# A change to a kernel

A Trainium2 kernel in raw Bass. Each change is traced through the code before it is run; then its result is given, and at the end why.

## The inputs

From the reference program:

~~~python
D_MODEL = 1024
BATCH = 1
SEQ = 512
DEPTH = 2
N_META = 16
N_MIXERS = 3
CHUNK = 64
LEAD_PAD = (-N_META) % CHUNK
RMS_EPS = 1e-6
D_FF = 4 * D_MODEL
GDN_QK_HEADS = 8
GDN_V_HEADS = 16
GDN_HEAD_DIM = 128
GDN_CONV = 4
GDN_QK_DIM = GDN_QK_HEADS * GDN_HEAD_DIM
GDN_V_DIM = GDN_V_HEADS * GDN_HEAD_DIM
GDN_CONV_DIM = 2 * GDN_QK_DIM + GDN_V_DIM
GDN_IN = GDN_CONV_DIM + GDN_V_DIM + 2 * GDN_V_HEADS
MLSTM_HEADS = 8
MLSTM_QK_DIM = D_MODEL // 2
MLSTM_V_DIM = D_MODEL
MLSTM_DQK = MLSTM_QK_DIM // MLSTM_HEADS
MLSTM_DV = MLSTM_V_DIM // MLSTM_HEADS
MLSTM_IN = 2 * MLSTM_QK_DIM + 2 * MLSTM_V_DIM + 2 * MLSTM_HEADS
GATE_SOFTCAP = 15.0
MLA_HEADS = 16
MLA_NOPE = 64
MLA_ROPE = 32
MLA_QK = MLA_NOPE + MLA_ROPE
MLA_V = 64
MLA_Q_RANK = 384
MLA_KV_RANK = 256
MLA_IN = MLA_Q_RANK + MLA_KV_RANK + MLA_ROPE
ROPE_THETA = 10000.0
Q_BLOCK = 128
N_GDN_LAYERS = len(range(0, DEPTH, N_MIXERS))
N_MLSTM_LAYERS = len(range(1, DEPTH, N_MIXERS))
DEPTH_2 = 1
CTX_LEN = 256
def setup_inputs(seed=0):
    out = dict(first_inputs(seed))
    for name, value in second_inputs(seed + 1).items():
        if name != "x":
            out[name + "_2"] = value
    return out
def setup_inputs(seed=0):
    import zlib
    import numpy as np
    out = dict(_drawn_inputs(seed))
    spreads = {}
    factors = {'gdn_norm': 3.801,
     'mlstm_norm': 8.0,
     'ctx_2': 5.472,
     'c_ctx_2': 8.0,
     'b_mod_2': 3.922,
     'norm1_g_2': 8.0,
     'norm2_g_2': 22.69,
     'ret_log_rate_2': 32.576,
     'ret_gn_g_2': 25.42,
     'q_norm_g_2': 8.0,
     'k_norm_g_2': 8.0,
     'final_norm_g_2': 7.536}
    for name, (base, spread) in spreads.items():
        noise = np.random.default_rng([zlib.crc32(name.encode()), seed]).standard_normal(out[name].shape)
        drawn = base * np.exp(spread * noise) if base else spread * noise
        out[name] = jnp.asarray(drawn.astype(out[name].dtype))
    for name, factor in factors.items():
        out[name] = (out[name] * factor).astype(out[name].dtype)
    return out
~~~

## The kernel

This version passes the check below. Parts that the changes do not touch are left out, as marked.

~~~python
from contextlib import ExitStack
import numpy as np
import concourse.bass as bass
from concourse import mybir
F32 = mybir.dt.float32
F32R = mybir.dt.float32r
U32 = mybir.dt.uint32
ALU = mybir.AluOpType
ACT = mybir.ActivationFunctionType
P = 128
D = 1024
KT = D // P
N_META, SEQ, CTX = 16, 512, 256
T = N_META + SEQ
EPS = 1e-6
# ... lines 16 to 20 left out
BLK = 16
# ... lines 22 to 24 left out
X_ROWS = 8 * N_BLK
# ... lines 26 to 28 left out
MH, MDK = 8, 64
GATE_CAP = 15.0
RH = 4
AH, AKV, AHD = 8, 2, 64
KEYS = SEQ + CTX
HB_COLS = 256
# ... lines 35 to 38 left out
HB_GDN_OUT = HB_GDN_IN + N_GDN_IN
N_Z = 8
HB_MLP0 = HB_GDN_OUT + 2 * N_Z
ONE_RAW, ONE_RAW_END = HB_GDN_OUT, HB_GDN_OUT + N_Z + 2
# ... lines 43 to 46 left out
HB_MLP1 = HB_MLS_OUT + 4
HB_B2_IN = HB_MLP1 + 32
N_B2_IN = 2816 // HB_COLS
HB_B2_OUT = HB_B2_IN + N_B2_IN
# ... lines 51 to 56 stand in the diff
for _name, _n in [("attn_norm0", 8), ("attn_norm1", 8), ("ffn_norm0", 8), ("ffn_norm1", 8), ("conv", 128),
                  ("gdn_norm", 1), ("mls_norm", 8), ("a_log", 1), ("dt_bias", 1), ("gate_bias", 1),
                  ("norm1_g", 8), ("norm2_g", 8), ("final_g", 8), ("ret_gn", 4), ("qk_norm", 6),
                  ("b_mod", 48), ("ret_rate", 8), ("l2_gain", 16)]:
    _param(_name, _n)
N_PARAMS = sum(w for _, w in PARAMS.values())
# ... lines 63 to 67 left out
SB_CONST = SB_H + KT * T * 4
CONST_BYTES = 5376
SB_XA = SB_CONST + CONST_BYTES
X_BYTES = KT * T * 4
SB_XB = SB_XA + 2 * X_BYTES
SB_G = SB_XB + 2 * X_BYTES
SB_END = 229368
class HalfBlock:
    def __init__(self, first, i=0, step=0):
        assert step % 2 == 0
        self.index = first + i * step if step else first
        self.turn = first // 2 + i * (step // 2) if step else first // 2
        self.slot = first % 2
        self.first, self.fixed = first, step == 0
        self.raw_slot = 1 if self.fixed and ONE_RAW <= first < ONE_RAW_END else self.slot
    def after(self, n):
        out = HalfBlock(self.first + n)
        if not self.fixed:
            out.index, out.turn = self.index + n, self.turn - self.first // 2 + (self.first + n) // 2
            out.fixed = False
        return out
    def exists(self):
        return not self.fixed or self.first < N_HB
def build_program(nc, A, out):
    with ExitStack() as ctx:
        sems = {}
        def S(name):
            if name not in sems:
                sems[name] = ctx.enter_context(nc.semaphore(name))
            return sems[name]
# ... lines 98 to 100 left out
        class Region:
            def __init__(self, start, end):
                self.next, self.end = start, end
            def take(self, name, shape, dt=F32):
                t = at(name, shape, self.next, dt)
                self.next += -(-int(np.prod(shape[1:])) * 4 // 32) * 32
                assert self.next <= self.end, (name, self.next - self.end)
                return t
# ... lines 109 to 113 left out
        ident = con.take("ident", [P, P])
# ... lines 115 to 119 left out
        head_stat = con.take("head_stat", [P, 96])
        head_one = con.take("head_one", [P, 16], F32R)
        head_st = [head_one[:, 8 * c:8 * c + 8] for c in range(2)]
        xa_hi = at("xa_hi", [P, KT, T], SB_XA, F32R)
        xa_lo = at("xa_lo", [P, KT, T], SB_XA + X_BYTES, F32R)
        xb_hi = at("xb_hi", [P, KT, T], SB_XB, F32R)
        xb_lo = at("xb_lo", [P, KT, T], SB_XB + X_BYTES, F32R)
        ps = ctx.enter_context(nc.psum_tensor("ps", [P, 8, 512], F32))
        def prm(name, i=None):
            a, n = PARAMS[name]
            return par[:, a:a + n] if i is None else par[:, a + i:a + i + 1]
        def prm_dyn(name, i):
            return par[:, bass.ds(i + PARAMS[name][0], 1)]
# ... lines 133 to 202 left out
        FULL = [(0, 0, T // 2), (1, T // 2, T // 2)]
        LATE = [(0, N_META, SEQ)]
        SH = (SEQ + 4) // 2
        SHIFTED = [(0, N_META - 4, SH), (1, N_META - 4 + SH, SH)]
        SHIFT_COLS = slice(N_META - 4, N_META)
        IN_ALL = (2 + 2 + 3 + 2 + 6) * 16
# ... lines 209 to 211 left out
        def pair(c, pieces):
            n = pieces[0][2]
            return ps[:, 2 * c:2 * c + len(pieces), 0:n]
# ... lines 215 to 220 left out
        def pe_hb(pe, hb, xhi, xlo, pieces, evac, tile, tiles=2, per_k=None, extra=None, at_=0, step=2, between=None, during=None, freed=None):
# ... lines 222 to 244 left out
        def act_split(act, hb):
            if not hb.exists():
                return
            act.wait_ge(S(f"w_raw{hb.slot}"), hb.turn * 16 + 16)
            if not (hb.fixed and hb.first < 2):
                act.wait_ge(S("tiles_done"), hb.index * 2 - 2)
            act.activation(whi[:, hb.slot], raw[:, hb.raw_slot], ACT.Copy).then_inc(S("w_hi"), 1)
        def dve_split(dve, hb):
            if not hb.exists():
                return
            dve.wait_ge(S("w_hi"), hb.index + 1)
            dve.tensor_tensor(wlo[:, hb.slot], raw[:, hb.raw_slot], whi[:, hb.slot].bitcast(F32),
                              ALU.subtract).then_inc(S("w_lo"), 1)
# ... lines 258 to 265 left out
        def pe_norm_sums(pe, turn, pieces, sq=n_sq, bank=7):
# ... lines 267 to 275 left out
        def pe_norm_rows(pe, turn, pieces, to=6):
# ... lines 277 to 282 left out
        def pe_norm(pe, turn, pieces, sq=n_sq, to=6):
            pe_norm_sums(pe, turn, pieces, sq, bank=4)
            pe_norm_rows(pe, turn, pieces, to)
        def pool_norm(pool, turn, pieces, sq=n_sq):
            for k in range(1, accumulated(turn) + 1):
                pool.wait_ge(S("norm_sq"), turn * KT + k + 1)
                if k > 1:
                    pool.wait_ge(S("norm_acc"), acc_before(turn) + k - 1)
                pool.tensor_tensor(flat(sq[:, 0], pieces), flat(sq[:, 0], pieces), flat(sq[:, k], pieces), ALU.add)\
                    .then_inc(S("norm_acc"), 1)
# ... lines 293 to 308 left out
        def act_norm(act, turn, use, y, pieces, dst=None, beside=None):
            hi = (dst or (xa_hi, xa_lo))[0]
# ... lines 311 to 329 left out
        def dve_norm(dve, turn, use, y_turn, src, pieces, gain, shift=None, dst=None, at_=6, split=None):
            hi, lo = dst or (xa_hi, xa_lo)
# ... lines 332 to 354 left out
        def pe_head_sums(pe, base, i, first, n, sq, buf, pieces, heads=1):
# ... lines 356 to 361 left out
        def pe_headnorm(pe, turn, base, n, sq, roots, pieces, heads=1, bufs=2, sums=True):
# ... lines 363 to 374 left out
            _, hi, lo = roots
# ... lines 376 to 385 left out
        def act_head_squares(act, base, n, src, first, sq, pieces, bufs=2):
            with act.Fori(0, n // bufs) as i:
                for c in range(bufs):
                    if bufs != n:
                        fixed_wait(act)
                        act.wait_ge(S("head_sums"), i * bufs + (base + c + 1 - bufs))
                    act.activation(flat(sq[:, c], pieces), flat(src[:, bass.ds(i * bufs + (first + c), 1)].rearrange("p a t -> p (a t)"), pieces),
                                   ACT.Square).then_inc(S("head_sq"), 1)
        def act_headnorm(act, turn, base, n, roots, pieces, heads=1):
            rows = n * heads
            act.wait_ge(S("head_rows"), turn + 1)
            for to in roots[:2]:
                act.activation(cols(to[0:rows], pieces), ps[0:rows, 6:6 + len(pieces), 0:pieces[0][2]], ACT.Sqrt).then_inc(S("head_rstd"), 1)
            with act.Fori(0, n // 2) as i:
                for c in range(2):
                    fixed_wait(act)
                    act.wait_ge(S("head_all"), i * 2 + (base + c + 1))
                    row = ident[0:rows, bass.ds(i * (2 * heads) + c * heads, heads)]
                    to = head_st[c][0:rows, 0:1]
                    if heads > 1:
                        to = hn_st[c][0:rows].rearrange("p (y t) -> p y t", y=heads)
                        row = row[:, :, None].to_broadcast([rows, heads, P // heads])
                    act.activation(to, row, ACT.Copy)\
                        .then_inc(S("head_st"), 1)
        def dve_headnorm(dve, turn, base, n, roots, src, first, pieces, mean, gain, heads=1, split=None):
            chunks, size = token_chunks(pieces)
            x = head_stat[0:size, 0:n * len(chunks) * heads]
            dve.wait_ge(S("head_sums"), base + n)
            dve.tensor_scalar(x, ps[0:size, 4, 0:n * len(chunks) * heads], mean, EPS, ALU.mult, ALU.add).then_inc(S("head_inv"), 1)
            dve.wait_ge(S("head_inv"), 2 * turn + 1)
            dve.reciprocal(x, x).then_inc(S("head_inv"), 1)
            if split:
                dve_split(dve, split)
            root_, hi, lo = (flat(x[0:n * heads], pieces) for x in roots)
            dve.wait_ge(S("head_rstd"), 2 * turn + 2)
            dve.tensor_tensor(lo, root_, hi.bitcast(F32), ALU.subtract).then_inc(S("head_lo"), 1)
            with dve.Fori(0, n // 2) as i:
                for c in range(2):
                    dve.wait_ge(S("head_all"), i * 2 + (base + c + 3))
                    x = cols(src[:, bass.ds(i * 2 + (first + c), 1)].rearrange("p a t -> p (a t)"), pieces)
                    dve.scalar_tensor_tensor(x, x, gain(i * 2 + c), ps[:, 4 + 2 * c:4 + 2 * c + len(pieces), 0:pieces[0][2]],
                                             ALU.mult, ALU.mult).then_inc(S("head_out"), 1)
# ... lines 428 to 444 left out
        def pe_two_layers(pe, base, first, groups, pieces, norm, peel=False, sums=None, squared=None, up=None):
            def group(i, hb, start=False):
                for j in range(4):
                    opening = dict(between=lambda: pe_norm_sums(pe, sums, pieces),
                                   during=((1, KT // 2), lambda: pe_norm_rows(pe, sums, pieces))) if start and j == 0 else {}
# ... lines 450 to 503 left out
        def dve_two_layers(dve, base, first, groups, pieces, scale=None, beside=None, rows=None, scaled=None, biased=False):
# ... lines 505 to 508 left out
            def group(i, hb, last=False):
# ... lines 510 to 538 left out
                for j in range(4):
                    dve_down(dve, "two_ev", hb.after(4 + j), j, pieces, scale, scaled=scaled if last else None,
                             split=not (last and j == 3 and scaled is None))
# ... lines 542 to 566 left out
        def pe_gdn_in(pe):
            pe.sem_inc(S("head_all"), 2)
# ... lines 569 to 575 left out
            pe_hb(pe, gdn_hb(0, 0), xa_hi, xa_lo, FULL, "conv_x", 0, between=lambda: pe_norm_sums(pe, 0, FULL),
                  during=((1, KT // 2), lambda: pe_norm_rows(pe, 0, FULL)))
# ... lines 578 to 621 left out
            dve.sem_inc(S("head_out"), 2)
            dve.wait_ge(S("head_sums"), 16)
            dve.tensor_scalar(x, ps[0:size, 4, 0:16 * len(chunks)], 1.0, EPS, ALU.mult, ALU.add).then_inc(S("head_inv"), 1)
            dve.wait_ge(S("head_inv"), 1)
            dve.reciprocal(x, x).then_inc(S("head_inv"), 1)
        def dve_l2_low(dve):
            root_, hi, lo = (x[0:16] for x in l2_roots)
            dve.wait_ge(S("head_rstd"), 2)
            dve.tensor_tensor(lo, root_, hi.bitcast(F32), ALU.subtract).then_inc(S("head_lo"), 1)
# ... lines 631 to 808 left out
        def pe_gdn(pe, join):
# ... lines 810 to 851 left out
            def half(t):
# ... lines 853 to 885 left out
                def freed(x):
# ... lines 887 to 972 left out
            for g, (hi, lo) in enumerate(((xa_hi, xa_lo), (xb_hi, xb_lo))):
                for j in range(4):
                    first = g == 0 and j == 0
                    pe_hb(pe, HalfBlock(HB_GDN_OUT + N_Z + 4 * g + j), hi, lo, FULL, "two_ev", 2 * KT + 8 * g + 2 * j,
                          per_k=("two_lo", KT * g + 2) if j == 0 else None, freed=evicted if first else None,
                          between=last_sums if first else None, during=((1, 5), last_roots_rows) if first else None)
            pe.sem_inc(S("head_all"), 16)
# ... lines 980 to 1080 left out
        def dve_gdn(dve):
# ... lines 1082 to 1104 left out
            def merge(s, b, wait, step):
                def part(at_):
# ... lines 1107 to 1110 left out
                between = g_P1[0:X_ROWS, b * s * s:(b + 1) * s * s].rearrange("p (i j) -> p i j", i=s)
                left, right, to = ((part(s), part((BLK + 1) * s), between), (part(0), between, part(s)))[step // 2]
# ... lines 1113 to 1359 left out
            act.sem_inc(S("head_sq"), 16)
            act.sem_inc(S("head_rows"), 1)
# ... lines 1362 to 1377 left out
        def dve_gdn_out(dve):
# ... lines 1379 to 1383 left out
            def low(t):
                hi, lo = (xa_hi, xa_lo) if t < KT else (xb_hi, xb_lo)
# ... lines 1386 to 1394 left out
            dve.sem_inc(S("head_out"), 16)
            dve.sem_inc(S("head_lo"), 1)
# ... lines 1397 to 1442 left out
            pe_hb(pe, HalfBlock(HB_MLS_GATES), xa_hi, xa_lo, FULL, "in_ev", 0, tiles=1, per_k=("norm_lo", 2 * KT), at_=4)
# ... lines 1444 to 1777 left out
            act.sem_inc(S("head_sq"), 8)
            act.sem_inc(S("head_st"), 8)
# ... lines 1780 to 1789 left out
        def dve_mls_out(dve):
            dve.sem_inc(S("out_ev"), 2)
            dve.sem_inc(S("head_out"), 8)
            dve.wait_ge(S("head_sums"), 40)
# ... lines 1794 to 1796 left out
            ins.then_inc(S("head_inv"), 1)
            dve.wait_ge(S("head_inv"), 5)
            dve.reciprocal(head_stat[0:CH, 0:8 * NCH], head_stat[0:CH, 0:8 * NCH]).then_inc(S("head_inv"), 1)
            root_, hi, lo = (x[0:8] for x in mh_roots)
            dve.wait_ge(S("head_rstd"), 6)
            dve.tensor_tensor(lo, root_, hi.bitcast(F32), ALU.subtract).then_inc(S("head_lo"), 1)
            dve.wait_ge(S("c_og"), NCH)
            def gated(t):
                dve.wait_ge(S("head_all"), 32 + 2 + t + 1)
                if t >= 2:
                    dve.wait_ge(S("gated_lo"), t - 1)
                dve.tensor_tensor(flat(mh_y[:, t % 2], LATE), ml[:, 8 + t, N_META:T], ps[:, 4 + t % 4, 0:SEQ], ALU.mult).then_inc(S("gated_y"), 1)
            def low(t):
                dve.wait_ge(S("gated_hi"), t + 1)
                dve.scalar_tensor_tensor(flat(xb_lo[:, t], LATE), flat(mh_y[:, t % 2], LATE), prm("mls_norm", t), flat(xb_hi[:, t], LATE).bitcast(F32),
                                         ALU.mult, ALU.subtract).then_inc(S("gated_lo"), 1)
# ... lines 1813 to 1817 left out
            for j in range(4):
                dve_down(dve, "out_ev", HalfBlock(HB_MLS_OUT + j), j, LATE, scaled=(3, lambda k: prm("ffn_norm1", k)))
        def pe_mls_out(pe):
            for j in range(4):
                pe_hb(pe, HalfBlock(HB_MLS_OUT + j), xb_hi, xb_lo, LATE, "out_ev", 2 * j, per_k=("gated_lo", 0) if j == 0 else None)
        TOK = [(0, 0, SEQ)]
        CTXP = [(0, 0, CTX)]
        b2_r = Region(SB_G, SB_END)
        b_rope = b2_r.take("b_rope", [P, 4, SEQ])
# ... lines 1827 to 1832 stand in the diff
        b_ctx_at = b2_r.next
        b_ctx = b2_r.take("b_ctx", [P, KT, CTX])
        b_mod = b2_r.take("b_mod", [P, MOD_GROUPS, 12])
        b_modc = b2_r.take("b_modc", [P, MOD_GROUPS, 4])
        mod_r = b2_r.take("mod_r", [P, 16])
        b_gain = b2_r.take("b_gain", [P, 3, KT])
        bc_r = Region(b_ctx_at, b_ctx_at + KT * CTX * 4)
# ... lines 1840 to 1844 left out
        b_half = bc_r.take("b_half", [P, 2])
# ... lines 1846 to 1850 left out
        ctx_sq = at("ctx_sq", [P, KT, CTX], SB_G + (KT + 6) * T * 4)
        bc_hi = at("bc_hi", [P, KT, CTX], SB_XB, F32R)
        bc_lo = at("bc_lo", [P, KT, CTX], SB_XB + KT * CTX * 4, F32R)
        bt_r = Region(SB_XB + 2 * KT * CTX * 4, SB_G)
        b_tau = bt_r.take("b_tau", [P, 2, SEQ + 3 * P])
        b_perm = bt_r.take("b_perm", [P, 2, P])
        r_qd = [[bt_r.take(f"r_qd{x}{d}", [P, SEQ]) for d in range(2)] for x in range(2)]
        b2_y = at("b2_y", [P, 2, 2 * SH], bt_r.next - 4 * SEQ * 4)
        r_w = [at(f"r_w{x}", [P, 4, SEQ], SB_XB + x * 4 * SEQ * 4) for x in range(2)]
        rt_r = Region(SB_XA, SB_XB)
# ... lines 1861 to 1870 stand in the diff
        a_kd = at("a_kd", [P, AKV, KEYS], SB_G + SEQ * 4)
        a_vt = bc_r.take("a_vt", [P, KEYS // P, P])
        aa_r = Region(SB_XA, rt_r.next)
        a_qst = [at("a_qst0", [P, SEQ], rt_r.next), aa_r.take("a_qst1", [P, SEQ])]
        rn_roots = head_roots("rn", aa_r.next)
        rn_sq = aa_r.take("rn_sq", [P, RH, T])
        a_vst = aa_r.take("a_vst", [P, KEYS // P, AHD])
# ... lines 1878 to 1886 left out
        def act_mod_c(act):
            act.wait_ge(S("in"), IN_FIRST + 32 + 48 + 32)
            act.activation(mod_c[:, :, :], mod_c[:, :, :], ACT.Silu).then_inc(S("mod_c"), 1)
# ... lines 1890 to 1903 left out
        def dve_mod_sums(dve, i, j):
# ... lines 1905 to 1907 left out
            for x in range(2):
                c, who = (j % 2, x) if j < 4 else (x, 0)
                n = 2 * j + x
                to = 12 + 2 * m + c if who else 2 * m + c
                dve.wait_ge(S("mod_sum"), i * MOD_SUMS + (n + 3))
                dve.scalar_tensor_tensor(mod_x[:, n % 2] if j < 4 else mod_w[:, m % 3, c], mod_w[:, m % 3, c], 1.0, mod_c[:, who], ALU.mult, ALU.mult,
                                         accum_out=mod_r[:, to:to + 1]).then_inc(S("mod_sum"), 1)
# ... lines 1915 to 1940 left out
        def dve_gains(dve, which, known):
            dve.wait_ge(S("mod_d"), known)
            for n in which:
                scale, g = ((mod_tiles("scale1"), "norm1_g"), (b_modc[:, 2:4, :], "norm1_g"), (mod_tiles("scale2"), "norm2_g"))[n]
                w = scale.shape[2]
                dve.scalar_tensor_tensor(b_gain[:, n, :].rearrange("p (a b) -> p a b", b=w), scale, 1.0,
                                         prm(g).rearrange("p (a b) -> p a b", b=w), ALU.add, ALU.mult).then_inc(S("mod_d"), 1)
            dve.wait_ge(S("mod_d"), known + len(which))
        def dve_mod(dve):
            dve_gains(dve, range(2, 3), GAINS1 + 1)
        def act_gains(act):
# ... lines 1952 to 1998 stand in the diff
                act.wait_ge(S("in_ev"), N_IN_BEFORE + 2 + t + 1)
# ... lines 2000 to 2014 stand in the diff
            dve_norm_rows(dve, 4, LATE)
# ... lines 2016 to 2028 stand in the diff
        def dve_decays(dve):
            dve.wait_ge(S("in"), IN_ALL)
            dve.wait_ge(S("gates_a"), MLS_A + 2)
            dve.tensor_scalar(b_big[:, :], b_e[:, :], 0.0625, None, ALU.is_ge).then_inc(S("gates_d"), 1)
            dve.tensor_scalar(b_s[:, :], b_e[:, :], 1.0 / N_SERIES, None, ALU.mult).then_inc(S("gates_d"), 1)
            for n in range(N_SERIES - 1, 0, -1):
                dve.wait_ge(S("gates_d"), MLS_D + N_SERIES - n + 1)
                dve.scalar_tensor_tensor(b_s[:, :], b_s[:, :], 1.0 / n, b_e[:, :], ALU.add, ALU.mult).then_inc(S("gates_d"), 1)
            dve.wait_ge(S("gates_d"), MLS_D + N_SERIES + 1)
            dve.tensor_tensor(b_lg[:, :], b_lg[:, :], b_s[:, :], ALU.add).then_inc(S("gates_d"), 1)
            dve.wait_ge(S("gates_d"), MLS_D + N_SERIES + 2)
            dve.tensor_tensor(b_lg[:, :], b_lg[:, :], b_big[:, :], ALU.mult).then_inc(S("gates_d"), 1)
            dve.wait_ge(S("gates_d"), MLS_D + N_SERIES + 3)
            dve.tensor_tensor(b_lg[:, :], b_lg[:, :], b_s[:, :], ALU.subtract).then_inc(S("gates_d"), 1)
            dve.wait_ge(S("gates_d"), MLS_D + N_SERIES + 4)
# ... lines 2044 to 2078 stand in the diff
                    q = b_q[:, bass.ds(i * 2 + x, 1), :].rearrange("p a t -> p (a t)")
                    pool.wait_ge(S("r_qe"), i * 4 + (2 * x + 2))
                    pool.sem_inc(S("pool_steps"), 1)
                    for d in range(2):
                        pool.tensor_tensor(r_qd[x][d][:, :], r_qd[x][d][:, :], q, ALU.mult).then_inc(S("q_decayed"), 1)
        def act_ret(act):
            act.sem_inc(S("r_out"), 2)
            with act.Fori(0, RH // 2) as i:
# ... lines 2087 to 2093 left out
                for x in range(2):
                    act.wait_ge(S("v_turned"), i * 2 + (MLS_HALVES + x + 1))
                    act.activation(r_vT[x][:, :, :], ps[:, 4 * x, :].rearrange("p (a t) -> p a t", a=4), ACT.Copy).then_inc(S("v_copied"), 1)
                for x in range(2):
                    act.wait_ge(S("r_sd"), i * 2 + (x + 1))
                    act.activation(r_S[x][:, :, :], ps[:, 4 * x, 0:2 * P].rearrange("p (a t) -> p a t", a=2), ACT.Copy).then_inc(S("r_S"), 1)
# ... lines 2100 to 2104 left out
        def dve_ret(dve):
            with dve.Fori(0, RH // 2) as i:
                for x in range(2):
                    fixed_wait(dve)
                    dve.wait_ge(S("r_o"), i * 2 + (x + 1))
                    dve.tensor_copy(r_st[x][:, :], b_kv[:, bass.ds(i * 2 + x, 1), :].rearrange("p a t -> p (a t)")).then_inc(S("r_st"), 1)
# ... lines 2111 to 2192 left out
        def dve_ret_stats(dve):
            x = head_stat[:, 0:RH * RET_CHUNKS]
            dve.wait_ge(S("head_sums"), RET_BASE + RH)
            dve.tensor_scalar(x, ps[:, 7, 0:RH * RET_CHUNKS], 1.0 / P, EPS, ALU.mult, ALU.add).then_inc(S("head_inv"), 1)
            dve.wait_ge(S("head_inv"), 2 * RET_TURN + 1)
            dve.reciprocal(x, x).then_inc(S("head_inv"), 1)
        def pe_ret_rows(pe):
            pe.wait_ge(S("head_inv"), 2 * RET_TURN + 2)
            for j in range(RET_CHUNKS):
                mm = pe.transpose(ps[0:RH, 7, j * P:(j + 1) * P], head_stat[:, j * RH:(j + 1) * RH], ident[:, :])
            mm.then_inc(S("head_rows"), 1)
        def act_ret_roots(act):
            act.activation(head_one[0:RH, 0:RH], ident[0:RH, 0:RH], ACT.Copy).then_inc(S("head_st"), 1)
            act.wait_ge(S("head_rows"), RET_TURN + 1)
            for to in rn_roots[:2]:
                act.activation(to[0:RH, 0:SEQ], ps[0:RH, 7, :], ACT.Sqrt).then_inc(S("head_rstd"), 1)
        def dve_ret_low(dve):
            root_, hi, lo = (x[0:RH, 0:SEQ] for x in rn_roots)
            dve.wait_ge(S("head_rstd"), 2 * RET_TURN + 2)
            dve.tensor_tensor(lo, root_, hi.bitcast(F32), ALU.subtract).then_inc(S("head_lo"), 1)
        def pe_ret_factor(pe, t):
            if t == 0:
                pe.wait_ge(S("head_lo"), RET_TURN + 1)
                pe.wait_ge(S("head_st"), RET_BASE + 1)
            else:
                pe.wait_ge(S("head_out"), RET_BASE + t + 2)
# ... lines 2219 to 2221 left out
            mm.then_inc(S("head_all"), 1)
        def dve_ret_scaled(dve, t):
            dve.wait_ge(S("head_all"), RET_BASE + t + 3)
            dve.scalar_tensor_tensor(b_q[:, t, :], b_q[:, t, :], prm("ret_gn", t), ps[:, 7, :], ALU.mult, ALU.mult)\
                .then_inc(S("head_out"), 1)
        def pe_att_values(pe):
            for t in range(KEYS // P):
                mm = pe.transpose(ps[:, 5 + 2 * (t // 4), (t % 4) * P:(t % 4 + 1) * P], b_av[:, t * P:(t + 1) * P], ident[:, :])
            mm.then_inc(S("at_vT"), 1)
        def act_att_values(act):
            act.wait_ge(S("at_vT"), 1)
            for n, m in ((0, 4), (1, 2)):
# ... lines 2234 to 2239 stand in the diff
                    dve.tensor_copy(a_kd[to, kv, 0:CTX], b_qk[at_, 5, 0:CTX])
                    dve.tensor_copy(a_kd[to, kv, CTX:KEYS], b_qk[at_, 4, :])
        N_IT = 2 * AKV
        N_UNIT = 8 * N_IT
# ... lines 2244 to 2248 left out
        def pool_att_queries(pool, it, y):
            if it:
                pool.wait_ge(S("at_s"), 8 * it - 4 + 4 * y)
            pool.tensor_tensor(a_qst[y][:, :], b_qk[:, it, :], b_half[:, y:y + 1].to_broadcast([P, SEQ]), ALU.mult).then_inc(S("at_q"), 1)
        def pool_att(pool):
            for it in range(N_IT):
# ... lines 2255 to 2258 left out
                pool.tensor_copy(a_vst[:, :, :], a_vt[:, :, it // 2 * AHD:it // 2 * AHD + AHD]).then_inc(S("at_q"), 1)
# ... lines 2260 to 2394 left out
        def dve_final(dve):
            dve_norm_stats(dve, 7, LATE, bank=4)
            dve.wait_ge(S("norm_all"), 8)
            for k in range(KT):
                x = cols(h[:, k], LATE)
                dve.scalar_tensor_tensor(x, x, prm("final_g", k), root(LATE), ALU.mult, ALU.mult).then_inc(S("norm_y"), 1)
        def sp_final(sp):
            for k in range(KT):
                sp.wait_ge(S("norm_y"), KT + k + 1)
                sp.dma_start(out[:, k, :], flat(h[:, k], LATE)).then_inc(S("out"), 16)
            sp.wait_ge(S("out"), 16 * KT)
        @block.sync
        def _(sp):
            def load(slot, index, parity=None):
                sp.dma_start(raw[:, slot].rearrange("p k c -> p (k c)"), A["weights"][bass.ds(index, 1), :, :].rearrange("a p n -> (a p) n"))\
                    .then_inc(S(f"w_raw{slot if parity is None else parity}"), 16)
# ... lines 2411 to 2418 left out
            sp.dma_start(ident[:, :], A["ident"]).then_inc(S("in"), 16)
            load(1, 1)
            with sp.Fori(1, (HB_GDN_OUT + 1) // 2) as i:
                for s in range(2):
                    sp.wait_ge(S("w_lo"), i * 2 + (s - 1))
                    load(s, i * 2 + s)
            sp_gdn(sp, load_at)
# ... lines 2426 to 2432 stand in the diff
            if N_HB % 2:
                sp.wait_ge(S("w_lo"), N_HB - 2)
                load(0, N_HB - 1)
            sp_final(sp)
        @block.gpsimd
        def _(pool):
            st = Stages(pool, "POOL")
            pool.memset(ones[:, :], 1.0).then_inc(S("set"), 1)
            pool.memset(conv_in[:, :, 0:3], 0.0).then_inc(S("set"), 1)
            for step in [
                lambda: (pool_gdn_gates(pool), pool_norm(pool, 0, FULL), pool.wait_ge(S("gates_z"), 2),
# ... lines 2444 to 2451 stand in the diff
            ]:
                step()
                st.end()
        @block.scalar
        def _(act):
# ... lines 2457 to 2461 left out
            act.sem_inc(S("in_ev"), 2)
            act.sem_inc(S("ctx_ev"), 2)
# ... lines 2464 to 2470 left out
            for step in [
                lambda: (act_split(act, HalfBlock(2)), act_norm_stats(act, 0, FULL), act_gdn_in(act)),
                lambda: (act_gdn(act), act_gdn_out(act),
# ... lines 2474 to 2478 left out
                         act_two_layers(act, 6, HB_MLP1, 4, LATE, ACT.Relu, 4, beside=act_mod_load, rows=3, scaled=lambda k: gain_col(0, k),
                                        opening=lambda: act_gains(act)),
                         act_norm_stats(act, 4, LATE),
                         act_squares(act, 5, b_ctx, CTXP, sq=ctx_sq),
# ... lines 2483 to 2493 stand in the diff
                         act_norm_stats(act, 7, LATE)),
            ]:
                step()
                st.end()
        @block.vector
        def _(dve):
# ... lines 2500 to 2506 left out
            for step in [
                lambda: dve_gdn_in(dve),
                lambda: (dve_gdn(dve), dve_gdn_out(dve),
# ... lines 2510 to 2513 left out
                         dve_mod_start(dve),
                         dve_two_layers(dve, 6, HB_MLP1, 4, LATE, beside=dve_mod_sums, rows=3, scaled=(4, lambda k: gain_col(0, k))),
                         dve_mod(dve),
                         dve_b2_rows(dve),
# ... lines 2518 to 2528 stand in the diff
                         dve_final(dve)),
            ]:
                step()
                st.end()
        @block.tensor
        def _(pe):
            st = Stages(pe, "PE")
            pe.wait_ge(S("set"), 2)
            pe.wait_ge(S("in"), IN_FIRST)
            for step in [
                lambda: pe_gdn_in(pe),
                lambda: (pe_gdn(pe, st.join),
                         pe_two_layers(pe, 2, HB_MLP0, 4, FULL, norm=1, sums=1),
                         pe_mls_in(pe),
                         pe_mls(pe),
                         pe_mls_rows(pe),
# ... lines 2545 to 2552 stand in the diff
                         pe.wait_ge(S("shift_lo"), 2),
                         pe_two_layers(pe, 10, HB_MLP2, 4, LATE, norm=6, peel=True, sums=6, squared=("out_ev", 2 * KT + 2), up=SHIFTED),
                         pe_norm(pe, 7, LATE)),
            ]:
# ... lines 2557 to 2620 left out
def host_constants():
# ... lines 2622 to 2633 left out
    pair = np.zeros((MH, 4, P), np.float32)
# ... lines 2635 to 2668 left out
~~~

## The check

Each version is built for the chip and then run in the instruction-level simulator with its race detector on. The run must end, and the outputs must be finite and agree with the reference within bounds. A version can fail by a data race, a semaphore race, a deadlock, NaN or inf, wrong values, a read of memory that it has not written, or a refusal by the build. The simulator fills memory that was never written with NaN and refuses most reads of bytes that still belong to an earlier tile.

## Change 1, to the kernel above

~~~diff
--- before.py
+++ after.py
@@ -51,6 +51,9 @@
 HB_MLP2 = HB_B2_OUT + 4
 N_HB = HB_MLP2 + 32
 MOD_GROUPS = 4
+B2_ORDER = [8, 9, 10, 0, 1, 2, 3, 4, 5, 6, 7]
+FIRST_PAIR = (HB_B2_OUT + 1) // 2
+B2_AQ, B2_AK, B2_AV, B2_RQ, B2_RK, B2_RV, B2_G = 0, 4, 5, 6, 10, 14, 18
 PARAMS = {}
 def _param(name, n):
     PARAMS[name] = (sum(w for _, w in PARAMS.values()), n)
@@ -1827,6 +1830,7 @@
         b2_r = Region(SB_G + 4 * 2 * T * 2, SB_END)
         b_q = b2_r.take("b_q", [P, RH, SEQ])
         b_kv = b2_r.take("b_kv", [P, RH, 2 * KEYS])
+        B_G_AT = b2_r.next
         b_g = b2_r.take("b_g", [P, RH, SEQ])
         b_qk = b2_r.take("b_qk", [P, 6, SEQ])
         b_av = b2_r.take("b_av", [P, KEYS])
@@ -1861,10 +1865,12 @@
         r_st, r_tt, r_vT, r_ck, r_cv, r_S = ([rt_r.take(f"r_{n}{x}", [P] + w) for x in range(2)]
                                              for n, w in (("st", [2 * KEYS]), ("tt", [SEQ + 3 * P]), ("vT", [4, P]), ("ck", [2, 2, P]),
                                                           ("cv", [2, P]), ("S", [2, P])))
-        rr_r = Region(SB_XA, SB_XB)
+        rr_r = Region(B_G_AT, B_G_AT + RH * SEQ * 4)
         rope_c = rr_r.take("rope_c", [P, 2, SEQ])
         rope_s = rr_r.take("rope_s", [P, 2, SEQ])
+        rr_r = Region(B_G_AT - (RH - 1) * 2 * KEYS * 4, B_G_AT)
         hn_roots = head_roots("hn", rr_r.next)
+        rr_r.next += 2 * T * 4
         hn_sq = rr_r.take("hn_sq", [P, 6, T])
         hn_st = [rr_r.take(f"hn_st{c}", [P, P], F32R) for c in range(2)]
         ret_y = at("ret_y", [P, SEQ], SB_G)
@@ -1952,47 +1958,108 @@
             act.wait_ge(S("mod_d"), GAINS1)
             act_shift_high(act, "shift1")
         N_IN_BEFORE = 2 * N_MLS_IN
-        N_CTX_TILES = 8
+        HEAD_TURN, HEAD_BASE, HEADS = 3, 40, 12
+        def pe_b2_heads(pe):
+            for t in range(6):
+                pe.wait_ge(S("head_sq"), HEAD_BASE + t + 1)
+                for j in range(SEQ // P):
+                    mm = pe.matmul(ps[:, 4, j * HEADS + 2 * t:j * HEADS + 2 * t + 2], hn_sq[:, t, j * P:(j + 1) * P], b_half[:, :],
+                                   start=True, stop=True)
+                mm.then_inc(S("head_sums"), 1)
+            pe.wait_ge(S("b2_out"), B2_AV + 1)
+            pe_att_values(pe)
+        def pe_b2_head_rows(pe):
+            pe.wait_ge(S("head_inv"), 2 * HEAD_TURN + 2)
+            for j in range(SEQ // P):
+                mm = pe.transpose(ps[0:HEADS, 6, j * P:(j + 1) * P], head_stat[:, j * HEADS:(j + 1) * HEADS], ident[:, :])
+            mm.then_inc(S("head_rows"), 1)
+        def pe_b2_factors(pe, i):
+            if i == 0:
+                pe.wait_ge(S("head_lo"), HEAD_TURN + 1)
+                pe.wait_ge(S("at_keys"), 2)
+            for c in range(2):
+                pe.wait_ge(S("head_st"), HEAD_BASE + 2 * i + c + 1)
+                pe.wait_ge(S("head_out"), HEAD_BASE + 2 * i + c + 1)
+                for part in hn_roots[1:]:
+                    mm = pe.matmul(ps[:, 4 + c, :], hn_st[c][0:HEADS, :], part[0:HEADS, 0:SEQ], start=part is hn_roots[1], stop=part is hn_roots[2])
+                mm.then_inc(S("head_all"), 1)
+        def act_b2_squares(act, tiles):
+            for t in tiles:
+                act.activation(hn_sq[:, t, 0:SEQ], b_qk[:, t, :], ACT.Square).then_inc(S("head_sq"), 1)
+        def act_b2_roots(act):
+            act.wait_ge(S("head_rows"), HEAD_TURN + 1)
+            for to in hn_roots[:2]:
+                act.activation(to[0:HEADS, 0:SEQ], ps[0:HEADS, 6, :], ACT.Sqrt).then_inc(S("head_rstd"), 1)
+        def act_b2_head_rows(act, i):
+            for c in range(2):
+                act.wait_ge(S("head_all"), HEAD_BASE + 2 * i + c + 1)
+                t = 2 * i + c
+                act.activation(hn_st[c][0:HEADS].rearrange("p (y t) -> p y t", y=2),
+                               ident[0:HEADS, 2 * t:2 * t + 2][:, :, None].to_broadcast([HEADS, 2, P // 2]), ACT.Copy).then_inc(S("head_st"), 1)
+        def dve_b2_head_stats(dve):
+            x = head_stat[:, 0:HEADS * SEQ // P]
+            dve.wait_ge(S("head_sums"), HEAD_BASE + 6)
+            dve.tensor_scalar(x, ps[:, 4, 0:HEADS * SEQ // P], 1.0 / AHD, EPS, ALU.mult, ALU.add).then_inc(S("head_inv"), 1)
+            dve.wait_ge(S("head_inv"), 2 * HEAD_TURN + 1)
+            dve.reciprocal(x, x).then_inc(S("head_inv"), 1)
+        def dve_b2_head_low(dve):
+            root_, hi, lo = (x[0:HEADS, 0:SEQ] for x in hn_roots)
+            dve.wait_ge(S("head_rstd"), 2 * HEAD_TURN + 2)
+            dve.tensor_tensor(lo, root_, hi.bitcast(F32), ALU.subtract).then_inc(S("head_lo"), 1)
+        def dve_b2_scaled(dve, i):
+            for c in range(2):
+                t = 2 * i + c
+                dve.wait_ge(S("head_all"), HEAD_BASE + t + 3)
+                dve.scalar_tensor_tensor(b_qk[:, t, :], b_qk[:, t, :], prm("qk_norm", t), ps[:, 4 + c, :], ALU.mult, ALU.mult)\
+                    .then_inc(S("head_out"), 1)
         def pe_b2_in(pe):
             ctx_of = (bc_hi, bc_lo, CTX)
-            def copied(n):
-                return lambda c: pe.wait_ge(S("ctx_ev"), n + (c + 1))
+            def block_of(j, ctx_before=None, between=None, during=None):
+                copied = None if ctx_before is None else lambda c: pe.wait_ge(S("ctx_ev"), ctx_before + c + 1)
+                pe_hb(pe, HalfBlock(HB_B2_IN + j), xa_hi, xa_lo, SHIFTED, "in_ev", N_IN_BEFORE + 2 * j,
+                      extra=ctx_of if copied else None, freed=copied, between=between, during=during)
             pe.wait_ge(S("shift_lo"), 1)
             pe_hb(pe, HalfBlock(HB_B2_IN), xa_hi, xa_lo, SHIFTED, "in_ev", N_IN_BEFORE, per_k=("norm_lo", 4 * KT),
                   freed=lambda c: pe.wait_ge(S("two_ev"), 16 * 10 + 1 + c),
                   between=lambda: pe_norm_sums(pe, 4, LATE), during=((1, KT // 2), lambda: pe_norm_rows(pe, 4, LATE)))
             pe_norm(pe, 5, CTXP, sq=ctx_sq, to=5)
-            pe_hb(pe, HalfBlock(HB_B2_IN + 1), xa_hi, xa_lo, SHIFTED, "in_ev", N_IN_BEFORE + 2)
+            block_of(1)
             pe.wait_ge(S("norm_lo"), 6 * KT)
-            with pe.Fori(0, 2) as i:
-                for s in range(2):
-                    pe_hb(pe, HalfBlock(HB_B2_IN + 2, i, 2).after(s), xa_hi, xa_lo, SHIFTED, "in_ev", i * 4 + (N_IN_BEFORE + 4 + 2 * s), extra=ctx_of,
-                          freed=copied(i * 4 + 2 * s))
-            with pe.Fori(0, 2) as i:
-                for s in range(2):
-                    pe_hb(pe, HalfBlock(HB_B2_IN + 6, i, 2).after(s), xa_hi, xa_lo, SHIFTED, "in_ev", i * 4 + (N_IN_BEFORE + 12 + 2 * s))
-            pe_hb(pe, HalfBlock(HB_B2_IN + 10), xa_hi, xa_lo, SHIFTED, "in_ev", N_IN_BEFORE + 20, extra=ctx_of, freed=copied(N_CTX_TILES))
+            block_of(2, ctx_before=0)
+            pe.wait_ge(S("in"), IN_ALL)
+            block_of(3, between=lambda: pe_b2_heads(pe), during=((1, KT // 2), lambda: pe_b2_head_rows(pe)))
+            block_of(4, between=lambda: pe_b2_factors(pe, 0))
+            pe_b2_factors(pe, 1)
+            block_of(5, ctx_before=2, between=lambda: pe_b2_factors(pe, 2))
+            for j in range(6, 9):
+                block_of(j, ctx_before=2 * j - 8)
+            for j in range(9, N_B2_IN):
+                block_of(j)
         def act_b2_loads(act):
             for n, (to, name) in enumerate(((b_rope, "rope"), (b_tau, "tau"), (b_perm, "perm"), (b_pos, "pos"),
                                             (b_lpos, "lpos"), (b_half, "half"))):
                 act.dma_start(to[:, :, :] if len(to.shape) == 3 else to[:, :], A[name]).then_inc(S("in"), 16)
         def act_b2_in(act, first, last):
             for t in range(first, last):
-                n, func, ctx_to = t % 4, ACT.Identity, None
-                if t < 4:
-                    to = b_q[:, n, :]
-                elif t < 8:
-                    to, ctx_to = b_kv[:, n, 0:SEQ], b_kv[:, n, 2 * SEQ:2 * SEQ + CTX]
-                elif t < 12:
-                    to, ctx_to = b_kv[:, n, SEQ:2 * SEQ], b_kv[:, n, 2 * SEQ + CTX:2 * KEYS]
-                elif t < 16:
-                    to, func = b_g[:, n, :], ACT.Silu
-                elif t < 20:
-                    to = b_qk[:, n, :]
-                elif t == 20:
+                func, ctx_to = ACT.Identity, None
+                if t < B2_AK:
+                    to = b_qk[:, t, :]
+                elif t == B2_AK:
                     to, ctx_to = b_qk[:, 4, :], b_qk[:, 5, 0:CTX]
+                elif t == B2_AV:
+                    to, ctx_to = b_av[:, CTX:KEYS], b_av[:, 0:CTX]
+                elif t < B2_RK:
+                    to = b_q[:, t - B2_RQ, :]
+                elif t < B2_RV:
+                    to, ctx_to = b_kv[:, t - B2_RK, 0:SEQ], b_kv[:, t - B2_RK, 2 * SEQ:2 * SEQ + CTX]
+                elif t < B2_G:
+                    to, ctx_to = b_kv[:, t - B2_RV, SEQ:2 * SEQ], b_kv[:, t - B2_RV, 2 * SEQ + CTX:2 * KEYS]
                 else:
-                    to, ctx_to = b_av[:, CTX:KEYS], b_av[:, 0:CTX]
+                    to, func = b_g[:, t - B2_G, :], ACT.Silu
+                if t == B2_RK + 1:
+                    act.wait_ge(S("head_out"), HEAD_BASE + 2 + 6)
+                if t == B2_G:
+                    act.wait_ge(S("rope_o"), len(ROPES))
                 if ctx_to is not None:
                     act.wait_ge(S("tiles_done"), (HB_B2_IN * 2 + t + 1))
                     act.activation(ctx_to, ps[:, 6 + t % 2, 0:CTX], ACT.Copy).then_inc(S("ctx_ev"), 1)
@@ -2000,15 +2067,44 @@
                 act.activation(to, b2_y[:, t % 2, 4:4 + SEQ], func, bias=b2_y[:, t % 2, 3:4]).then_inc(S("b2_out"), 1)
                 if t % 2 and t < 2 * N_B2_IN - 1:
                     act_split(act, HalfBlock(HB_B2_IN + t // 2 + 2))
+                if t == 3:
+                    act_b2_squares(act, range(0, 4))
+                if t == 5:
+                    act.wait_ge(S("set"), 8 + 8 + 1)
+                    act_b2_squares(act, range(4, 6))
+                if t == 6:
+                    act_att_values(act)
+                    act_b2_roots(act)
+                    act_b2_head_rows(act, 0)
+                if t in (8, 9):
+                    act_b2_head_rows(act, t - 7)
+                if t == 13:
+                    act_decay_rates(act)
         def dve_b2_in(dve, first, last):
             for t in range(first, last):
                 dve.wait_ge(S("tiles_done"), HB_B2_IN * 2 + t + 1)
                 if t >= 2:
                     dve.wait_ge(S("b2_out"), t - 1)
-                dve.scalar_tensor_tensor(b2_y[:, t % 2, :].rearrange("p (a b) -> p a b", b=SH), pair(t % 2, SHIFTED), P ** -0.5 if t < 4 else 1.0,
+                dve.scalar_tensor_tensor(b2_y[:, t % 2, :].rearrange("p (a b) -> p a b", b=SH), pair(t % 2, SHIFTED),
+                                         P ** -0.5 if B2_RQ <= t < B2_RK else 1.0,
                                          cols(rstd, SHIFTED), ALU.mult, ALU.mult).then_inc(S("in_ev"), 1)
                 if t % 2 and t < 2 * N_B2_IN - 1:
                     dve_split(dve, HalfBlock(HB_B2_IN + t // 2 + 2))
+                if t == 6:
+                    dve_b2_head_stats(dve)
+                if t == 7:
+                    dve_b2_head_low(dve)
+                if 8 <= t <= 10:
+                    dve_b2_scaled(dve, t - 8)
+                if 9 <= t <= 13:
+                    dve_rope(dve, t - 9)
+                if 14 <= t <= 17:
+                    dve_rope(dve, 2 * t - 23)
+                    dve_rope(dve, 2 * t - 22)
+                if t == 18:
+                    dve_att_keys(dve)
+                if t == 19:
+                    dve_decays(dve)
         def dve_b2_rows(dve):
             dve.memset(rstd[:, SHIFT_COLS], 1.0).then_inc(S("shift_one"), 1)
             dve_norm_stats(dve, 4, LATE)
@@ -2016,13 +2112,14 @@
             dve.wait_ge(S("shift_one"), 1)
             dve.wait_ge(S("norm_r"), RAW_TURNS.index(4) + 1)
         def pool_b2_in(pool):
-            pool.memset(b_qk[:, 5, CTX:SEQ], 0.0)
+            pool.memset(b_qk[:, 5, CTX:SEQ], 0.0).then_inc(S("set"), 1)
         MLS_A, MLS_D = GDN_A + 9, GDN_D + 27
-        def act_decays(act):
+        def act_decay_rates(act):
             act.wait_ge(S("in"), IN_ALL)
             act.activation(b_e[:, :], prm("ret_rate"), ACT.Exp).then_inc(S("gates_a"), 1)
             act.wait_ge(S("gates_a"), MLS_A + 1)
             act.activation(b_lg[:, :], b_e[:, :], ACT.Ln, bias=1.0, scale=-1.0).then_inc(S("gates_a"), 1)
+        def act_decays(act):
             act.wait_ge(S("gates_d"), MLS_D + N_SERIES + 6)
             act.activation(b_dec[:, :, :, :], b_dec[:, :, :, :], ACT.Exp).then_inc(S("gates_a"), 1)
         N_SERIES = 8
@@ -2044,35 +2141,34 @@
             for d in range(2):
                 dve.tensor_tensor(b_dec[:, d], b_lg[:, d * RH:(d + 1) * RH, None].to_broadcast([P, RH, 2]),
                                   b_lpos[:, d, None, :].to_broadcast([P, RH, 2]), ALU.mult).then_inc(S("gates_d"), 1)
-        ROPES = [(b_q[:, t, :], 0) for t in range(RH)] + [(b_kv[:, t, 0:SEQ], 0) for t in range(RH)] + \
-                [(b_qk[:, t, :], 1) for t in range(5)]
-        NORMED = 2 * RH
-        def pe_rope(pe, tiles):
-            for t in tiles:
-                x, kind = ROPES[t]
-                if t >= 4:
-                    pe.wait_ge(S("rope_s"), t - 3)
-                if t == NORMED:
-                    pe.wait_ge(S("head_out"), 46 + 2)
-                pe.matmul(ps[:, t % 4, :], b_perm[:, kind, :], x, start=True, stop=True).then_inc(S("rope_x"), 1)
+        ROPES = [(b_qk[:, t, :], 1) for t in range(5)] + [(b_q[:, t, :], 0) for t in range(RH)] + \
+                [(b_kv[:, t, 0:SEQ], 0) for t in range(RH)]
+        TURNED = ([(a, a ^ 64, 64) for a in range(0, P, 64)], [(a, a ^ 32, 32) for a in range(0, P, 32)])
+        def turned_before(n):
+            return sum(len(TURNED[kind]) for _, kind in ROPES[:n])
+        def rope_ready(eng, n):
+            if n < 5:
+                eng.wait_ge(S("head_out"), HEAD_BASE + 2 + n + 1)
+            else:
+                eng.wait_ge(S("b2_out"), B2_RQ + (n - 5) + 1)
         def pool_rope(pool):
             pool.wait_ge(S("in"), IN_ALL)
-            for t, (x, kind) in enumerate(ROPES):
-                if t >= 2:
-                    pool.wait_ge(S("rope_o"), t - 1)
-                if t == NORMED:
-                    pool.wait_ge(S("head_out"), 46 + 2)
-                pool.tensor_tensor(rope_c[:, t % 2], x, b_rope[:, 2 * kind], ALU.mult).then_inc(S("rope_c"), 1)
-        def dve_rope(dve, tiles):
-            for t in tiles:
-                x, kind = ROPES[t]
-                dve.wait_ge(S("rope_x"), t + 1)
-                if t >= 2:
-                    dve.wait_ge(S("rope_o"), t - 1)
-                dve.tensor_tensor(rope_s[:, t % 2], ps[:, t % 4, :], b_rope[:, 2 * kind + 1], ALU.mult).then_inc(S("rope_s"), 1)
-                dve.wait_ge(S("rope_s"), t + 1)
-                dve.wait_ge(S("rope_c"), t + 1)
-                dve.tensor_tensor(x, rope_c[:, t % 2], rope_s[:, t % 2], ALU.add).then_inc(S("rope_o"), 1)
+            for n, (x, kind) in enumerate(ROPES):
+                rope_ready(pool, n)
+                if n >= 2:
+                    pool.wait_ge(S("rope_o"), n - 1)
+                pool.tensor_tensor(rope_c[:, n % 2], x, b_rope[:, 2 * kind], ALU.mult).then_inc(S("rope_c"), 1)
+        def dve_rope(dve, n):
+            x, kind = ROPES[n]
+            dve.wait_ge(S("in"), IN_ALL)
+            rope_ready(dve, n)
+            if n >= 2:
+                dve.wait_ge(S("rope_o"), n - 1)
+            for a, b, w in TURNED[kind]:
+                dve.tensor_tensor(rope_s[b:b + w, n % 2], x[a:a + w], b_rope[a:a + w, 2 * kind + 1], ALU.mult).then_inc(S("rope_s"), 1)
+            dve.wait_ge(S("rope_s"), turned_before(n + 1))
+            dve.wait_ge(S("rope_c"), n + 1)
+            dve.tensor_tensor(x, rope_c[:, n % 2], rope_s[:, n % 2], ALU.subtract).then_inc(S("rope_o"), 1)
         def pool_ret(pool):
             with pool.Fori(0, RH // 2) as i:
                 for x in range(2):
@@ -2234,6 +2330,7 @@
                 act.activation(a_vt[:, 4 * n:4 * n + m, :], ps[:, 5 + 2 * n, 0:m * P].rearrange("p (a t) -> p a t", a=m), ACT.Copy)\
                     .then_inc(S("at_keys"), 1)
         def dve_att_keys(dve):
+            dve.wait_ge(S("rope_o"), len(ROPES))
             for kv in range(AKV):
                 for y in range(2):
                     to, at_ = slice(64 * y, 64 * y + 64), slice(64 * kv, 64 * kv + 64)
@@ -2426,7 +2523,14 @@
             for n in range(ONE_RAW_END + 2, ONE_RAW_END + 3):
                 sp.wait_ge(S("w_lo"), n - 1)
                 load_at(n)
-            with sp.Fori((ONE_RAW_END + 3) // 2, N_HB // 2) as i:
+            with sp.Fori((ONE_RAW_END + 3) // 2, HB_B2_IN // 2) as i:
+                for s in range(2):
+                    sp.wait_ge(S("w_lo"), i * 2 + (s - 1))
+                    load(s, i * 2 + s)
+            for n in range(HB_B2_IN // 2 * 2, FIRST_PAIR * 2):
+                sp.wait_ge(S("w_lo"), n - 1)
+                load(n % 2, HB_B2_IN + B2_ORDER[n - HB_B2_IN] if HB_B2_IN <= n < HB_B2_OUT else n)
+            with sp.Fori(FIRST_PAIR, N_HB // 2) as i:
                 for s in range(2):
                     sp.wait_ge(S("w_lo"), i * 2 + (s - 1))
                     load(s, i * 2 + s)
@@ -2444,8 +2548,7 @@
                          pool.memset(g_diag[:, :, :], 0.0).then_inc(S("set"), 1), pool.memset(qkv[:, :, T:TP], 0.0).then_inc(S("set"), 1),
                          pool.memset(g_S[:, :, :], 0.0).then_inc(S("set"), 1), pool_differences(pool, 0)),
                 lambda: (pool_gdn(pool), pool_norm(pool, 1, FULL), pool_norm(pool, 2, FULL), pool_mls_gates(pool), pool_mls(pool),
-                         pool_norm(pool, 3, LATE), pool_norm(pool, 4, LATE), pool_norm(pool, 5, CTXP, sq=ctx_sq), pool_b2_in(pool)),
-                lambda: pool_rope(pool),
+                         pool_norm(pool, 3, LATE), pool_norm(pool, 4, LATE), pool_norm(pool, 5, CTXP, sq=ctx_sq), pool_b2_in(pool), pool_rope(pool)),
                 lambda: (pool_ret(pool), pool_att_queries(pool, 0, 0)),
                 lambda: pool_att(pool),
                 lambda: (pool_norm(pool, 6, LATE), pool_norm(pool, 7, LATE)),
@@ -2483,11 +2586,9 @@
                          act_b2_in(act, 0, 2),
                          act_norm(act, 5, 5, 0, CTXP, dst=(bc_hi, bc_lo)),
                          act_b2_loads(act),
-                         act_b2_in(act, 2, 2 * N_B2_IN)),
-                lambda: (act_head_squares(act, 40, 6, b_qk, 0, hn_sq, TOK, bufs=6),
-                         act_split(act, HalfBlock(HB_B2_OUT + 1)), act_decays(act),
-                         act_headnorm(act, 3, 40, 6, hn_roots, TOK, heads=2), act_att_values(act)),
-                lambda: act_ret(act),
+                         act_b2_in(act, 2, 2 * N_B2_IN),
+                         act_decays(act)),
+                lambda: (act_split(act, HalfBlock(HB_B2_OUT + 1)), act_ret(act)),
                 lambda: act_att(act),
                 lambda: (act_b2_out(act),
                          act_two_layers(act, 10, HB_MLP2, 4, LATE, ACT.Relu, 7, rows=6, biased=True),
@@ -2518,11 +2619,7 @@
                          dve_b2_in(dve, 0, 2),
                          dve_norm(dve, 5, 5, 0, b_ctx, CTXP, lambda k: gain_col(1, k), shift=(ctx_shift, 0), dst=(bc_hi, bc_lo), at_=5),
                          dve_b2_in(dve, 2, 2 * N_B2_IN)),
-                lambda: (dve_rope(dve, range(0, 4)), dve_decays(dve),
-                         dve_headnorm(dve, 3, 40, 6, hn_roots, b_qk, 0, TOK, 1.0 / AHD, lambda i: prm_dyn("qk_norm", i), heads=2,
-                                      split=HalfBlock(HB_B2_OUT + 1)),
-                         dve_rope(dve, range(4, len(ROPES)))),
-                lambda: (dve_ret(dve), dve_att_keys(dve)),
+                lambda: (dve_ret(dve), dve_split(dve, HalfBlock(HB_B2_OUT + 1))),
                 lambda: dve_att(dve),
                 lambda: (dve_b2_out(dve),
                          dve_two_layers(dve, 10, HB_MLP2, 4, LATE, scale=lambda k: mod_col("gate2", k), rows=6, biased=True),
@@ -2545,8 +2642,6 @@
                          pe_mls_out(pe),
                          pe_two_layers(pe, 6, HB_MLP1, 4, LATE, norm=3, sums=3, squared=("out_ev", KT + 2)),
                          pe_b2_in(pe)),
-                lambda: (pe.wait_ge(S("in"), IN_ALL), pe_rope(pe, range(0, 4)), pe_att_values(pe),
-                         pe_headnorm(pe, 3, 40, 6, hn_sq, hn_roots, TOK, heads=2, bufs=6), pe_rope(pe, range(4, len(ROPES)))),
                 lambda: pe_ret(pe),
                 lambda: pe_att(pe),
                 lambda: (pe_b2_out(pe),
~~~

### Trace

1. Hunks, in order.
- Constants: `B2_ORDER`, `FIRST_PAIR` and tile starts 0, 4, 5, 6, 10, 14, 18.
- `B_G_AT` is recorded. `rope_c`/`rope_s` move into `b_g`. `hn_roots`, `hn_sq` and `hn_st` move into `b_kv[1..3]`.
- New head-norm helpers use PSUM banks 4, 5, 6, 7 and the `head_*` and `at_keys` counts.
- `pe_b2_in` is unrolled with `between`/`during`. `act_b2_in` and `dve_b2_in` take a new tile map and interleaved work.
- The memset increments `set`. The decays are split.
- Rope loses its permutation matmul and becomes partition-shifted DVE products with a subtract.
- `dve_att_keys` waits on `rope_o`. The weight loads are reordered. Stages merge, and the split of `HB_B2_OUT + 1` moves.

2. Weight order. Old half-blocks held rq 0-1, rk 2-3, rv 4-5, g 6-7, aq 8-9, ak/av 10. The new order 8, 9, 10, 0..7 gives t=0-3 aq, 4 ak, 5 av, 6-9 rq, 10-13 rk, 14-17 rv, 18-21 g, which equals the constants. The scale `P ** -0.5` follows 6..9. Loader ranges meet: pairs up to `HB_B2_IN // 2`, singles to `FIRST_PAIR*2`, then pairs. The wait n-1 equals i*2+s-1, so loads stay one per index.

3. Context counts. `ctx_ev` starts at 2. Block 2 waits 1, 2; block 5 waits 3, 4; blocks 6, 7, 8 wait 5/6, 7/8, 9/10. Context tiles are 4, 5, 10..17, ten in all, so from block 5 on each wait means the previous context tile of the same bank was copied.

4. Space for `hn_*`. Three `b_kv` tiles are 3*6144 = 18432 bytes. Taken: 4224 + 6*2112 + 2*512 = 17920. Only 512 remain, but it fits. The body of `head_roots` is left out. If it places three 2112-byte rows, `lo` lies on `hn_sq[:,0]`; it is written after `head_rstd`, which follows `head_sums` 46, so the squares are already read.

5. Does `hn_sq` hit live `ctx_sq`? `b_kv[1]` starts at SB_G + 8448 + 8192 + 6144 = +22784; `ctx_sq` is +29568..+37760, so they overlap. ACT writes squares at t=3, after `in_ev` for t=3. That follows `tiles_done` of block 1, which PE issues after `pe_norm(pe, 5, ...)`. The old bytes are finished by then.

6. Release of the same bytes: t=10 writes `b_kv[0]`, outside the area. At t=11 ACT waits `head_out` 40+2+6 = 48. Printed increments give 2+16+16+8 = 42 before, plus six scalings, hence 48. Those scalings follow every read of roots and `hn_st`. The line `if t == B2_RK + 1` closes it, and it stands before the context copy.

7. PE/ACT/DVE cycle? Block 3: tile 6, then `pe_b2_heads` needs `head_sq` 46 (ACT t=3 and t=5) and `b2_out` 6. Tile 7 at k=4 needs `head_inv` 8, issued by DVE after evacuating t=6. ACT at t=6 waits `at_vT` and `head_rows`, both reachable. Its split for block 4 came at t=5, and that for block 5 comes at t=7. Block 4's `between` needs `head_lo` 4 (DVE t=7), `at_keys` 2 and `head_st` 41, 42 (ACT t=6). Factors 1 need `head_st` 43, 44 (ACT t=8) and `head_out` 43, 44 (DVE t=8 after `head_all` 43, 44). Factors 2 need `head_st` 45, 46 (ACT t=9) and `head_out` 45, 46 (DVE t=9). DVE t=10 then sees 47, 48. At DVE t=9 the split precedes the scaling, and ACT also splits before its rows. No cycle appears.

8. PSUM. `pe_att_values` writes banks 5 and 7. Bank 7 held the context of t=5, whose copy precedes the waited `b2_out` 6 on strictly in-order ACT. Bank 6 takes the transposes after the t=4 copy; its next writer is tile 10, after factors waited for `head_lo`. Bank 4 sums are read before `head_inv`, and factors into 4 and 5 follow `at_keys` 2 and `head_out`. The Trainium skill's PSUM page calls simultaneous access to one bank and quadrant a collision; each pair here has a wait.

9. `set` wait: `8 + 8 + 1`. Most increments of `set` are in left-out lines. The memset follows `pool_norm(5)` on Pool; the total cannot be formed, so this stays a residual risk of an early pass or a hang. The form of the number suggests a deliberate count, no more.

10. Rope reach. DVE t=9..13 runs n=0..4; t=14..17 runs 5,6 / 7,8 / 9,10 / 11,12: thirteen, equal to `len(ROPES)`. n=12 waits `b2_out` 14, produced at t=13. `rope_c` reuse waits `rope_o` n-1 on Pool. DVE waits all `rope_s` pieces and `rope_c` before overwriting `x`. ACT writes `b_g` at t=18 only after `rope_o` 13. DVE issued 11 and 12 before t=18, so nothing blocks.

11. Rope operands. Input slices both start at partition `a`, so the two SBUF inputs share a quadrant, as the Trainium skill's VectorE page asks. The output starts at b = a^64 or a^32, all multiples of 32. Every partition of `rope_s` is written.

12. Rope sign: new out[b] = x[b]cos[b] - x[a]sin[a]. Old: plus (perm·x)[b]·sin[b]. They agree if `b_perm` is a plain exchange and the sine rows carry opposite signs in the halves. A signed permutation with an unsigned sine table would make half the rows wrong. The host lines are left out; the name `perm` and the deliberate switch to subtract fit the first form.

13. `a_kd` sits at SB_G+2048..+8192, inside `b_rope` (+0..+8192). It is now written at t=18, with the rope stage no longer joined beforehand. The added `dve.wait_ge(S("rope_o"), len(ROPES))` orders it after every table read: Pool's products precede `rope_c`, which precedes `rope_o`.

14. Early `b_qk` writes at t=0 lie at SB_G+49408 onward, apart from `ctx_sq` and outside `b_ctx`. Norm scratch placements are left out. DVE stats use 48 columns of `head_stat`'s 96. `b_half` is covered for PE by `IN_ALL` before block 3.

15. Decays: rates at ACT t=13, series at DVE t=19, final Exp after the loop; `gates_a` and `gates_d` keep their order. The moved split needs `tiles_done` = 2*HB_B2_OUT, which holds after the last input tile, and its DVE half follows `dve_ret`; no earlier PE consumer appears.

16. Weighing: no printed line gives a failure. The riskiest new access is reuse of `b_kv[1..3]` as head scratch, closed by the `head_out` 48 wait. Left open are the rope sign, the `set` total and unseen scratch addresses. The forecast is a pass.

Verdict before the run: it passes the check (chance of passing: 77 in 100).

### Result

The version failed with a data race.

~~~text
RaceCondition: Single-core race (core 0)
READ(b_qk_155) without proper synchronization with prior op WRITE(b_qk_155) which is Activation instruction #885, but this READ is only synchronized with Activation instructions through #878.
Prior Instruction I-2845 : ACT Activation wait:S[in_ev]>=29 out=[dt.float32@b_qk_155_set+1024:[[3072, 128], [1, 512]]] in=[dt.float32@b2_y_182_set+4:[[1032, 128], [1, 512]], dt.float32@b2_y_182_set+3:[[1032, 128], [1, 1]], 1, 0] func=ActivationFunctionType.Identity  update:S[b2_out]++1
Current Instruction I-2853 : ACT Activation out=[dt.float32@hn_sq_202_set+1056:[[3168, 128], [1, 512]]] in=[dt.float32@b_qk_155_set+1024:[[3072, 128], [1, 512]], 0, 1, 0] func=ActivationFunctionType.Square  update:S[head_sq]++1
~~~

## Trying a fix

The message's write is ACT's evacuation of input tile 2: `b_qk` offset 1024 is 2*512. Its read is the `Square` of that tile in `act_b2_squares`, since `hn_sq` offset 1056 is 2*528. The change calls the squares right after t=3. Just before, ACT waited for `in_ev` of t=3, whose DVE producer waits for `b2_out` t-1 = 2. That covers tiles 0 and 1 only; program order on ACT does not make tile 2's write complete. Tile 3 has the same gap. So do tiles 4 and 5 at t=5: that producer waited for 4, and the `set` wait covers the memset alone. Each square needs `b2_out` t+1. A wait inside `act_b2_squares` serves both calls; for tile 5 it also follows the earlier context copy.

~~~diff
--- before.py
+++ after.py
@@ -1986,4 +1986,5 @@
         def act_b2_squares(act, tiles):
             for t in tiles:
+                act.wait_ge(S("b2_out"), t + 1)
                 act.activation(hn_sq[:, t, 0:SEQ], b_qk[:, t, :], ACT.Square).then_inc(S("head_sq"), 1)
         def act_b2_roots(act):
~~~

`b2_out` starts at zero and rises once per tile, so counts 1 to 4 are already issued at t=3 and 5 and 6 at t=5. The added waits therefore cover every square's input and cannot block. No space or increment changes. What remains is a fault that the first race hid: the `set` total, the rope sign, or scratch bytes in left-out lines. The other new reads found in print have their waits, so a pass is likely. Chance of passing: 77 in 100.

The patched version passed the check.

The pass confirms that the squares were the only fault this check reports. The patched version was not run on a chip. The wait cures it and keeps the interleaving. One clause is loose: "Each square needs `b2_out` t+1" is untrue of tile 5, whose columns come from t=4's context copy and the memset; count 5 would do, and 6 also waits for t=5's write to `b_av`. Nor do the added waits "cover every square's input": the columns that the memset writes in tile 5 still rest on the `set` wait. The waits for tiles 0 and 1 only repeat existing order.

## Why change 1 failed

The deciding rule, which the race detector applies, is that issue order on one engine does not order a read after a write. Before the change the squares stood at the head of the ACT stage after the one that held `act_b2_in`, and each stage closes with `st.end()`; that boundary likely ordered them, though the body of `Stages` is left out.

For the chip it is unclear. The Trainium skill's VectorE page measured stale same-engine reads, one on ScalarE, but one intervening DVE op removed them; here at least one ACT instruction lies between each pair. Not run.

The trace in hindsight. The forecast of a pass was wrong. No step asked who orders ACT's own writes of `b_qk` before `act_b2_squares` reads them; step 9 took up only the memset's. Step 5 checked only the destination, the old `ctx_sq` bytes, and step 14 only the addresses of the `b_qk` writes. Step 7 used "`head_sq` 46 (ACT t=3 and t=5)" for liveness only, and did not ask whether the squares' inputs had landed.

The printed code showed otherwise: the new `act_b2_squares` has no wait at all, while `act_decay_rates` waits on `gates_a` between its own Exp and the Ln that reads it.

Step 6 also misstated its evidence: of 2+16+16+8 only 2, 16 and 8 are printed as `sem_inc`; the base of 42 rests on `HEAD_BASE` plus 2. Step 16 ranked the wrong access as riskiest, and its "no printed line gives a failure" was false: the squares without a wait are printed. The patched version leaves the places of steps 9 and 12 unchanged, and it passes.

To carry over. When a change makes an engine read back what it wrote itself, find the wait or the explicit drain that covers that write, a wait by the write's own count or by that of a later compute instruction on the same engine, and count any indirect chain through another engine tile by tile.
